# A change to a kernel

A Trainium2 kernel in raw Bass. Each change is traced through the code before it is run; then its result is given, and at the end why.

## The inputs

From the reference program:

~~~python
D_MODEL = 1024
BATCH = 1
SEQ = 256
DEPTH = 2
DEC_BATCH = 1
DEC_SEQ = 1024
PAST_LEN = 128
HEAD_DIM = 64
D_MIX = D_MODEL
D_DIL = 3 * D_MIX // 8
D_NA = D_MIX // 4
D_CONV = D_MIX - D_DIL - D_NA
N_DIL_HEADS = D_DIL // HEAD_DIM
N_NA_HEADS = D_NA // HEAD_DIM
D_IN = 3 * D_MIX
CONV_WIDTH = 3
DIL_BRANCHES = ((128, 1), (512, 4), (2048, 16))
DIL_BLOCK = 128
GRID_W = 64
NA_ROWS = 8
NA_COLS = 16
NA_COL_BLOCK = 16
NA_KEY_COLS = 32
ROPE_THETA = 10000.0
D_FF = -(-8 * D_MODEL // (3 * 256)) * 256
RMS_EPS = 1e-6
kernel_name = 'hybrid_bidir_conv_dilated_natten_encoder'
_drawn_inputs = setup_inputs
def setup_inputs(seed: int = 0) -> dict:
    key = jax.random.key(seed)
    ks = jax.random.split(key, 14)
    nrm = lambda k, shape, scale: jax.random.normal(k, shape, jnp.float32) * scale
    gain = lambda k: 1.0 + 0.05 * jax.random.normal(k, (DEPTH, D_MODEL), jnp.float32)
    return {
        'x_prompt': nrm(ks[0], (BATCH, SEQ, D_MODEL), 1.0),
        'x_sample': nrm(ks[1], (DEC_BATCH, DEC_SEQ, D_MODEL), 1.0),
        'g_pre_mix': gain(ks[2]),
        'w_in': nrm(ks[3], (DEPTH, D_MODEL, D_IN), D_MODEL ** -0.5),
        'conv_w': nrm(ks[4], (DEPTH, CONV_WIDTH, D_CONV), CONV_WIDTH ** -0.5),
        'rpb': nrm(ks[5], (DEPTH, N_NA_HEADS, 2 * NA_ROWS - 1, 2 * NA_COLS - 1), 0.2),
        'w_out': nrm(ks[6], (DEPTH, D_MIX, D_MODEL), D_MIX ** -0.5),
        'g_post_mix': gain(ks[7]),
        'g_pre_ffn': gain(ks[8]),
        'w_gate': nrm(ks[9], (DEPTH, D_MODEL, D_FF), D_MODEL ** -0.5),
        'w_up': nrm(ks[10], (DEPTH, D_MODEL, D_FF), D_MODEL ** -0.5),
        'w_down': nrm(ks[11], (DEPTH, D_FF, D_MODEL), D_FF ** -0.5),
        'g_post_ffn': gain(ks[12]),
    }
def setup_inputs(seed=0):
    import zlib
    import numpy as np
    out = dict(_drawn_inputs(seed))
    spreads = {}
    factors = {}
    for name, (base, spread) in spreads.items():
        noise = np.random.default_rng([zlib.crc32(name.encode()), seed]).standard_normal(out[name].shape)
        drawn = base * np.exp(spread * noise) if base else spread * noise
        out[name] = __import__('jax').numpy.asarray(drawn.astype(out[name].dtype))
    for name, factor in factors.items():
        out[name] = (out[name] * factor).astype(out[name].dtype)
    return out
~~~

## The kernel

This version passes the check below. Parts that the changes do not touch are left out, as marked.

~~~python
from contextlib import ExitStack
import numpy as np
import concourse.bass as bass
from concourse import mybir
F32 = mybir.dt.float32
F32R = mybir.dt.float32r
ALU = mybir.AluOpType
ACT = mybir.ActivationFunctionType
P = 128
DEPTH = 2
D = 1024
KT = D // P
S_SAMPLE, S_PROMPT = 1024, 256
T = S_SAMPLE + S_PROMPT
CHUNKS = ((0, 512), (512, 512), (1024, 256))
NCH = len(CHUNKS)
# ... lines 17 to 35 left out
        return 4, 4
    return i - 2, 5
NA_UNITS = [(i, h) + na_keys(i) for i in range(TILES) for h in range(2)]
def quads(nkt):
    return [(a, min(4, nkt - a)) for a in range(0, nkt, 4)]
N_DQ = sum(len(quads(u[3])) for u in DIL_UNITS)
N_NQ = sum(len(quads(u[3])) for u in NA_UNITS)
NU = len(DIL_UNITS)
LAST = 4
MIXED_ORDER = (0, 1, 2, 3, 5, 6, 7, LAST)
ATT = dict(scored=NU, masked=NU, exped=NU, pv=NU, o_tmp=NU, recip=NU, y=NU, yt=TILES, yb=TILES,
           yout=1, vt=3, vh=3, vl=3, stack_hi=6, stack_lo=6)
UPDATE = dict(sq=48, part=42, sumd=6, rooted=6, rstd=6, joined=24, z=48, xh=24, xl=24)
PER = {
    "layer0": dict(gains=1, gmix=1, tab=1, trip=1, unit=3, gained=3),
    "dil": dict(trip=2, unit=6, gained=6, group=18, tp=N_DQ, pth=N_DQ, ptl=N_DQ, swap=8, cell=16,
                cw=1, cout=1, gated=2, convolved=2, **ATT),
    "na": dict(trip=1, unit=3, gained=3, group=9, tp=N_NQ, pth=N_NQ, ptl=N_NQ, cell=5, bias_in=4,
               **ATT),
    "out": dict(trip=7, unit=21, group=24, mload=6, mlast=3, mhi=24, mlo=24, **UPDATE),
    "ffn0": dict(cleared=1, unit=1, gained=1, group=3, gate=3, sig=3, sgr=3),
    "ffn": dict(trip=2, unit=6, gained=4, group=36, gate=6, sig=6, sgr=6, h=6, hh=6, hl=6),
    "ffn1": dict(unit=5, gained=3, group=33, gate=3, sig=3, sgr=3, h=6, hh=6, hl=6),
    "upd": dict(trip=2, **UPDATE),
}
COUNT = {"layer0": 1, "dil": 3, "na": 2, "out": 1, "ffn0": 1, "ffn": 10, "ffn1": 1, "upd": 1}
FIRST = dict(group=9, gained=1, drained=6, lo=3, cell=1, yout=1, cout=1, sq=24, part=21, sumd=3, rooted=3,
             rstd=3, xh=24, xl=24)
# ... lines 64 to 69 stand in the diff
    for c in range(NCH):
        for nb in range(KT):
            order.append(("y", c, nb))
            if c:
# ... lines 74 to 81 stand in the diff
        added = [e for e in order if e[2]]
        self.add = {e: n for n, e in enumerate(added)}
    def last_add(self, kind, c):
        return self.add[kind, c, KT - 1] + 1
SQ_OUT, SQ_UPD = Squares(squares_out()), Squares(squares_upd())
SQ_IN = Squares([("x", c, k) for c in range(NCH) for k in range(KT)])
EVENT = {("y", c): 2 * c for c in range(NCH)} | {("x", c): 2 * c + 1 for c in range(NCH)}
EVENT_IN = {("x", c): c for c in range(NCH)}
START = dict.fromkeys(("sq", "part", "sumd", "rooted", "rstd", "xh", "xl"), 0)
class At:
    def __init__(self, layer):
        self.base = {}
        self.names = {k for p in PER.values() for k in p} | set(SAME)
        for k in self.names:
            per = sum(PER[s].get(SAME.get(k, k), 0) * COUNT[s] for s in ORDER)
            self.base[k] = layer * per + FIRST.get(k, 0)
    def __getitem__(self, k):
        return self.base[k]
    def step(self, section, times=1):
        for k in self.names:
            self.base[k] = self.base[k] + times * PER[section].get(SAME.get(k, k), 0)
    def after(self, section, times=1):
        return self.body(section, times)
    def body(self, section, it):
        new = At.__new__(At)
        new.names = self.names
        new.base = {k: self.base[k] + it * PER[section].get(SAME.get(k, k), 0)
# ... lines 109 to 126 left out
def build(nc, x, w_in, w_out, w_gate, w_up, w_down, gains, conv_w, rpb, tables, small, mixed, out):
    with ExitStack() as ctx:
        at = [SCRATCH]
# ... lines 130 to 134 left out
        XH = place("XH", [P, KT, T], F32R)
        XL = place("XL", [P, KT, T], F32R)
        X = place("X", [P, KT, T], offset=at[0] - KT * T * 4)
        RS = place("RS", [P, T])
        RAW = [place(f"RAW{s}", [P, KT, P]) for s in range(3)]
        WH, WL = [], []
        for s in range(4):
            WH.append(place(f"WH{s}", [P, KT, P], F32R))
            WL.append(place(f"WL{s}", [P, KT, P], F32R))
# ... lines 144 to 159 left out
        KL = [place(f"KL{h}", [P, T], F32R) for h in range(2)]
# ... lines 161 to 174 left out
        PTL = [place("PTL0", [P, 2, 4, P], F32R, offset=w3 + 4096),
               place("PTL1", [P, 2, 4, P], F32R, offset=tab - 4096)]
        at[0] = base
# ... lines 178 to 181 left out
        RT = place("RT", [P, 512])
# ... lines 183 to 188 left out
        at[0] = past_norms
        ACC = place("ACC", [P, KT, T])
        past_acc = at[0]
        HH = [place(f"HH{j}", [P, T], F32R) for j in range(2)]
        HL = [place(f"HL{j}", [P, T], F32R) for j in range(2)]
# ... lines 194 to 198 left out
        PS = ctx.enter_context(nc.psum_tensor("PS", [P, 8, 512], F32))
        def sem(name):
            return ctx.enter_context(nc.semaphore(name))
# ... lines 202 to 215 left out
        s_lo = sem("lo")
        s_group = sem("group")
        s_drained = sem("drained")
# ... lines 219 to 225 left out
        s_joined = sem("joined")
# ... lines 227 to 259 left out
        s_hl = sem("hl")
        s_cleared = sem("cleared")
# ... lines 262 to 274 left out
        def _(sp):
# ... lines 276 to 278 left out
            def load(at, k, matrix, L, col, ring=0, apart=False):
                slot = (ring + k) % 3
                sp.wait_ge(s_lo, at["lo"] + (k - 2))
# ... lines 282 to 286 left out
            def load_down(at, k, L, row):
                slot = (1 + k) % 3
                sp.wait_ge(s_lo, at["lo"] + (k - 2))
# ... lines 290 to 292 left out
            with sp.Fori(0, DEPTH) as L:
# ... lines 294 to 334 left out
                for c, (t0, n) in enumerate(CHUNKS):
# ... lines 336 to 365 left out
                at.step("upd")
# ... lines 367 to 372 left out
        def _(pool):
# ... lines 374 to 383 left out
            def low(at, k, slot_w, ring=0):
                slot = (ring + k) % 3
                pool.wait_ge(s_hi, at["hi"] + (k + 1))
                nc.gpsimd.tensor_tensor(WL[slot_w][:, :, :], RAW[slot][:, :, :],
                                        WH[slot_w][:, :, :].bitcast(F32), ALU.subtract) \
                    .then_inc(s_lo, 1)
            def add_square(at, order, event, kind, c, i):
                if i == 0:
                    return
                n = CHUNKS[c][1]
                k = order.add[kind, c, i]
                pool.wait_ge(s_sq, at["sq"] + (order.sq[kind, c, i] + 1))
                if i > 1:
                    pool.wait_ge(s_part, at["part"] + (order.add[kind, c, i - 1] + 1))
                nc.gpsimd.tensor_tensor(SSUM[kind][:, 0:n], SSUM[kind][:, 0:n], SQ[:, k % 2, 0:n],
                                        ALU.add).then_inc(s_part, 1)
            def join(c, used):
                t0, n = CHUNKS[c]
                for k in range(KT):
                    pool.wait_ge(s_group, used)
                    nc.gpsimd.tensor_tensor(X[:, k, t0:t0 + n],
                                            XL[:, k, t0:t0 + n].bitcast(F32),
                                            XH[:, k, t0:t0 + n].bitcast(F32), ALU.add) \
                        .then_inc(s_joined, 1)
            pool.sem_inc(s_lo, 3)
            pool.sem_inc(s_gained, 1)
            for kind, c, i in SQ_IN.sq:
                add_square(START, SQ_IN, EVENT_IN, kind, c, i)
            with pool.Fori(0, DEPTH) as L:
# ... lines 413 to 419 left out
                with pool.Fori(0, 3) as j:
# ... lines 421 to 428 left out
                    for k, (t0, n, o) in enumerate(CONV_PARTS):
                        pool.wait_ge(s_drained, b["drained"] + 15)
# ... lines 431 to 435 left out
                    for t0, n, o in CONV_PARTS:
                        pool.wait_ge(s_drained, b["drained"] + 18)
# ... lines 438 to 449 left out
                for c in range(NCH):
                    join(c, at["group"])
# ... lines 452 to 457 left out
                for c in range(NCH):
                    for nb in range(KT):
                        add_square(at, SQ_OUT, EVENT, "y", c, nb)
                        unit_low(8 * c + nb + 3)
                        for k in STEPS[nb] if c else ():
                            if k < KT:
                                add_square(at, SQ_OUT, EVENT, "x", c - 1, k)
                for k in range(KT):
                    add_square(at, SQ_OUT, EVENT, "x", NCH - 1, k)
                at.step("out")
                def scaled_gate(at, i, c):
                    t0, n = CHUNKS[c]
                    pool.wait_ge(s_sig, at["sig"] + (i + 1))
                    nc.gpsimd.tensor_tensor(SG[:, t0:t0 + n], SG[:, t0:t0 + n], RS[:, t0:t0 + n],
                                            ALU.mult).then_inc(s_sgr, 1)
                for c in range(NCH):
                    scaled_gate(at, c, c)
                at.step("ffn0")
                with pool.Fori(0, 10) as j:
                    b = at.body("ffn", j)
                    for k, w in ((0, 1), (1, 0), (2, 1)):
                        gain(b, k, k, 2, ring=1)
                        low(b, k, w, ring=1)
                    for c in range(NCH):
                        scaled_gate(b, c, c)
                    gain(b, 3, 3, 2, ring=1)
                    low(b, 3, 0, ring=1)
                    low(b, 4, 2, ring=1)
                    low(b, 5, 3, ring=1)
                    for c in range(NCH):
                        scaled_gate(b, 3 + c, c)
                at.step("ffn", 10)
                for k, w in ((0, 1), (1, 0), (2, 1)):
                    gain(at, k, k, 2, ring=1)
                    low(at, k, w, ring=1)
                for c in range(NCH):
                    scaled_gate(at, c, c)
                low(at, 3, 2, ring=1)
                low(at, 4, 3, ring=1)
# ... lines 497 to 504 stand in the diff
        def _(act):
            def high(at, k, slot_w, free, gained=None, ring=0):
                slot = (ring + k) % 3
                if gained is None:
                    act.wait_ge(loads[slot], 16 * (at["trip"] + ((ring + k) // 3 + 1)))
                else:
                    act.wait_ge(s_gained, at["gained"] + (gained + 1))
                act.wait_ge(s_group, at["group"] + free)
                nc.scalar.activation(WH[slot_w][:, :, :], RAW[slot][:, :, :], ACT.Copy) \
                    .then_inc(s_hi, 1)
            def square(at, order, event, src, kind, c, i):
                n = CHUNKS[c][1]
                if i == 0:
                    if (kind, c - 1) in event:
                        act.wait_ge(s_sumd, at["sumd"] + (event[kind, c - 1] + 1))
                    elif at is not START:
                        act.wait_ge(s_sumd, at["sumd"])
                    dst = SSUM[kind][:, 0:n]
                else:
                    k = order.add[kind, c, i]
                    if k >= 2:
                        act.wait_ge(s_part, at["part"] + (k - 1))
                    elif at is not START:
                        act.wait_ge(s_part, at["part"])
                    dst = SQ[:, k % 2, 0:n]
                nc.scalar.activation(dst, src, ACT.Square).then_inc(s_sq, 1)
            def root(at, event, n):
                act.wait_ge(s_sumd, at["sumd"] + (event + 1))
                if event or at is not START:
                    act.wait_ge(s_rstd, at["rstd"] + event)
                nc.scalar.activation(RT[:, 0:n], PS[:, SUM_BANK, 0:n], ACT.Sqrt, scale=1.0 / D,
                                     bias=EPSC[:, 0:1]).then_inc(s_rooted, 1)
            def new_high(at, order, Y, t_y, c, i):
                t0, n = CHUNKS[c]
                act.wait_ge(s_z, at["z"] + 16 * c + 2 * (i + 1))
                nc.scalar.activation(XH[:, i, t0:t0 + n], Y[:, i, t_y:t_y + n], ACT.Copy) \
                    .then_inc(s_xh, 1)
                square(at, order, EVENT, Y[:, i, t_y:t_y + n], "x", c, i)
            act.wait_ge(s_started, 1)
            for c, (t0, n) in enumerate(CHUNKS):
                for i in range(KT):
                    act.wait_ge(s_turned, 8 * c + i + 1)
                    nc.scalar.activation(XH[:, i, t0:t0 + n], PS[:, XBANKS[i % 4], 0:n], ACT.Copy) \
                        .then_inc(s_xh, 1)
                    square(START, SQ_IN, EVENT_IN, PS[:, XBANKS[i % 4], 0:n], "x", c, i)
                root(START, c, n)
# ... lines 551 to 562 left out
            def swap_halves(b, src, group, cell):
                act.wait_ge(s_drained, b["drained"] + group)
# ... lines 565 to 569 left out
            def split_v(b, parts):
                for g in parts:
                    bank, a, n = VBANKS[g]
                    act.wait_ge(s_vt, b["vt"] + (g + 1))
                    ps = PS[:, bank, 0:n * P].rearrange("p (t h d) -> p t h d", h=2, d=HD)
                    nc.scalar.activation(V[:, a:a + n, :, 0:HD], ps, ACT.Copy).then_inc(s_vh, 1)
            def attention(b, units, banks, beside):
# ... lines 577 to 583 left out
                def o_low(u):
# ... lines 585 to 588 left out
                    nc.scalar.activation(OT[:, u % 2, :], PS[:, banks[u % 2], HD:P],
                                         ACT.Copy, scale=RC[:, u % 4:u % 4 + 1]) \
                        .then_inc(s_o_tmp, 1)
                def y_block(i):
# ... lines 593 to 595 left out
                    nc.scalar.activation(YB[:, i * P:(i + 1) * P],
                                         PS[:, banks[1], 0:P], ACT.Copy) \
# ... lines 598 to 601 left out
                for u in range(NU + 2):
                    if u < NU:
                        for g, (a, n) in enumerate(quads(units[u][3])):
# ... lines 605 to 607 left out
                            nc.scalar.activation(
                                PTH[u % 2][:, g, 0:n, :].rearrange("p t q -> p (t q)"),
                                PS[:, 4 + g, 0:n * P], ACT.Copy).then_inc(s_pth, 1)
# ... lines 611 to 621 left out
            with act.Fori(0, DEPTH) as L:
# ... lines 623 to 645 left out
                with act.Fori(0, 2) as j:
                    b = at.body("na", j)
                    split_k(b, lambda: act.wait_ge(s_drained, b["drained"] + 3))
                    split_q(b, lambda: act.wait_ge(s_drained, b["drained"] + 6))
# ... lines 650 to 661 left out
                def mixed_high(c):
                    t0, n = CHUNKS[c]
                    act.wait_ge(s_mload, 16 * (at["mload"] + 2 * (c + 1)))
                    act.wait_ge(s_group, at["group"] + 8 * c)
# ... lines 666 to 671 left out
                for c, (t0, n) in enumerate(CHUNKS):
                    for nb in range(KT):
                        act.wait_ge(s_drained, at["drained"] + (8 * c + nb + 1))
                        square(at, SQ_OUT, EVENT, YO[c % 2][:, nb, 0:n], "y", c, nb)
                        if nb == KT - 1 and c + 1 < NCH:
                            mixed_high(c + 1)
                        unit_high(8 * c + nb + 3)
                        if c and nb == 0:
                            root(at, EVENT["y", c - 1], CHUNKS[c - 1][1])
                        for k in STEPS[nb] if c else ():
                            if k < KT:
                                new_high(at, SQ_OUT, YO[(c - 1) % 2], 0, c - 1, k)
                    if c:
                        root(at, EVENT["x", c - 1], CHUNKS[c - 1][1])
                root(at, EVENT["y", 2], CHUNKS[2][1])
                for k in range(KT):
                    new_high(at, SQ_OUT, YO[0], 0, 2, k)
                root(at, EVENT["x", 2], CHUNKS[2][1])
                at.step("out")
                def silu(at, i, c):
                    t0, n = CHUNKS[c]
# ... lines 693 to 695 left out
                def hidden_high(at, i, t, c):
                    t0, n = CHUNKS[c]
                    act.wait_ge(s_h, at["h"] + (i + 1))
                    nc.scalar.activation(HH[t][:, t0:t0 + n], HT[:, i % 2, 0:n], ACT.Copy) \
                        .then_inc(s_hh, 1)
                for c in range(NCH):
                    silu(at, c, c)
                at.step("ffn0")
                with act.Fori(0, 10) as j:
                    b = at.body("ffn", j)
                    high(b, 0, 1, -27, gained=0, ring=1)
                    high(b, 1, 0, -24, gained=1, ring=1)
                    for c in range(NCH):
                        hidden_high(b, c, 0, c)
                    high(b, 2, 1, 3, gained=2, ring=1)
                    for c in range(NCH):
                        silu(b, c, c)
                    high(b, 3, 0, 6, gained=3, ring=1)
                    high(b, 4, 2, 0, ring=1)
                    high(b, 5, 3, 0, ring=1)
                    for c in range(NCH):
                        hidden_high(b, 3 + c, 1, c)
                    for c in range(NCH):
                        silu(b, 3 + c, c)
                at.step("ffn", 10)
                high(at, 0, 1, -27, gained=0, ring=1)
                high(at, 1, 0, -24, gained=1, ring=1)
                for c in range(NCH):
                    hidden_high(at, c, 0, c)
                high(at, 2, 1, 3, gained=2, ring=1)
                for c in range(NCH):
                    silu(at, c, c)
                high(at, 3, 2, 0, ring=1)
                high(at, 4, 3, 0, ring=1)
                for c in range(NCH):
                    hidden_high(at, 3 + c, 1, c)
# ... lines 732 to 739 stand in the diff
                            root(at, EVENT["x", c], n)
                    else:
                        act.wait_ge(s_drained, at["drained"] + (8 * c + i + 1 - 24))
                        square(at, SQ_UPD, EVENT, ACC[:, i, t0:t0 + n], "y", c, i)
                at.step("upd")
            for i in range(TILES):
                act.wait_ge(s_zt, 2 * i + 2)
                if i >= 2:
                    act.wait_ge(zouts[i % 2], 16 * (i // 2))
                nc.scalar.activation(ZO[:, i % 2, 0:512], PS[:, (2 * i) % 4, :], ACT.Copy) \
                    .then_inc(s_zo, 1)
                nc.scalar.activation(ZO[:, i % 2, 512:1024], PS[:, (2 * i + 1) % 4, :], ACT.Copy) \
                    .then_inc(s_zo, 1)
        @block.vector
        def _(dve):
            def scale_out(b, g, dst, t0, n, bank, factor=None):
                dve.wait_ge(s_group, b["group"] + (g + 1))
                if factor is None:
                    ins = nc.vector.tensor_tensor(dst, PS[:, bank, 0:n], RS[:, t0:t0 + n], ALU.mult)
                else:
                    ins = nc.vector.scalar_tensor_tensor(dst, PS[:, bank, 0:n], factor,
                                                         RS[:, t0:t0 + n], ALU.mult, ALU.mult)
                return ins
            def drain_unit(b, k, dst, factor=None):
                for c, (t0, n) in enumerate(CHUNKS):
                    scale_out(b, 3 * k + c, dst[:, t0:t0 + n], t0, n, QKV_BANKS[k][c], factor) \
                        .then_inc(s_drained, 1)
            def rope(b, X, block, factor):
                dve.wait_ge(s_tab, 16 * (b["tab"]))
                dve.wait_ge(s_swap, b["swap"] + 4 * (block + 1))
                dve.wait_ge(s_drained, b["drained"] + 3 * (block + 1))
                for Z, col in ((X, 1920), (TC, 1920 + 1024)):
# ... lines 772 to 776 left out
                nc.vector.tensor_tensor(X[:, 0:T], X[:, 0:T], TC[:, 0:T], ALU.add).then_inc(s_cell, 1)
# ... lines 778 to 792 left out
            def split_v(b):
                for g, (bank, a, n) in enumerate(VBANKS):
                    dve.wait_ge(s_vh, b["vh"] + (g + 1))
                    ps = PS[:, bank, 0:n * P].rearrange("p (t h d) -> p t h d", h=2, d=HD)
# ... lines 797 to 799 left out
            def attention(b, units, banks, table, beside=None):
                starts = quad_starts(units)
                def mask(u):
# ... lines 803 to 807 left out
                    ps = PS[:, 2 * (u % 2):2 * (u % 2) + 2, :].rearrange("p b n -> p (b n)")
                    nc.vector.tensor_tensor_reduce(PR[:, u % 2, 0:nkt * P], ps[:, 0:nkt * P],
                                                   table(i, h, nkt), -1.0, 3e38, ALU.add, ALU.min,
                                                   NM[:, u % 4:u % 4 + 1]).then_inc(s_masked, 1)
                def normalise(u):
# ... lines 813 to 816 left out
                    nc.vector.scalar_tensor_tensor(YN[:, i % 2, h * HD:h * HD + HD],
                                                   PS[:, banks[u % 2], 0:HD],
                                                   RC[:, u % 4:u % 4 + 1], OT[:, u % 2, :],
                                                   ALU.mult, ALU.add).then_inc(s_y, 1)
# ... lines 821 to 823 left out
                for u in range(NU + 1):
                    if beside is not None:
                        beside(u)
                    if u < NU:
                        for g, (a, n) in enumerate(quads(units[u][3])):
                            dve.wait_ge(s_pth, b["pth"] + (starts[u] + g + 1))
                            high = PTH[u % 2][:, g, 0:n, :].rearrange("p t q -> p (t q)")
                            nc.vector.tensor_tensor(
                                PTL[u % 2][:, g, 0:n, :].rearrange("p t q -> p (t q)"),
                                PS[:, 4 + g, 0:n * P], high.bitcast(F32), ALU.subtract) \
# ... lines 834 to 842 left out
            def one_over(at, event, dst):
                dve.wait_ge(s_rooted, at["rooted"] + (event + 1))
                nc.vector.reciprocal(dst, RT[:, 0:dst.shape[1]]).then_inc(s_rstd, 1)
            def step(at, Y, t_y, c, k, which):
                t0, n = CHUNKS[c]
                if k == 0:
                    dve.wait_ge(s_rstd, at["rstd"] + (EVENT["y", c] + 1))
                if k < KT:
                    z = Y[:, k, t_y:t_y + n]
                    nz = at["z"] + (16 * c + 2 * k)
                    nc.vector.scalar_tensor_tensor(z, z, GL[:, which * KT - KT + k:which * KT - KT + k + 1],
                                                   RT[:, 0:n], ALU.mult, ALU.mult).then_inc(s_z, 1)
                    dve.wait_ge(s_joined, at["joined"] + (8 * c + k + 1))
                    dve.wait_ge(s_z, nz + 1)
                    nc.vector.tensor_tensor(z, z, X[:, k, t0:t0 + n], ALU.add) \
                        .then_inc(s_z, 1)
                if k:
                    i = k - 1
                    dve.wait_ge(s_xh, at["xh"] + (8 * c + i + 1))
                    nc.vector.tensor_tensor(XL[:, i, t0:t0 + n], Y[:, i, t_y:t_y + n],
                                            XH[:, i, t0:t0 + n].bitcast(F32), ALU.subtract) \
                        .then_inc(s_xl, 1)
            nc.vector.memset(EPSC[:, :], EPS).then_inc(s_started, 1)
            nc.vector.memset(GP[:, KT:], 1.0).then_inc(s_started, 1)
            dve.sem_inc(s_drained, 6)
# ... lines 868 to 870 left out
            for c, (t0, n) in enumerate(CHUNKS):
                for i in range(KT):
                    dve.wait_ge(s_sq, 8 * c + i + 1)
                    nc.vector.tensor_tensor(XL[:, i, t0:t0 + n], PS[:, XBANKS[i % 4], 0:n],
                                            XH[:, i, t0:t0 + n].bitcast(F32), ALU.subtract) \
                        .then_inc(s_xl, 1)
                one_over(START, c, RS[:, t0:t0 + n])
# ... lines 878 to 886 left out
            with dve.Fori(0, DEPTH) as L:
                at = At(L)
                at.step("layer0")
                with dve.Fori(0, 3) as j:
# ... lines 891 to 901 left out
                    def convolution(u):
                        if 2 <= u < 20 and u % 2 == 0:
                            g = u // 2 - 1
                            t0, n = CHUNKS[g % 3]
# ... lines 906 to 908 left out
                            scale_out(b, 9 + g, Z[:, t0:t0 + n], t0, n, 7).then_inc(s_drained, 1)
# ... lines 910 to 917 left out
                        if u in (17, 19):
                            tap = {17: 0, 19: 2}[u]
                            dve.wait_ge(s_cell, b["cell"] + (14 if tap == 0 else 15))
                            nc.vector.scalar_tensor_tensor(TA[:, 0:T + 1], TC[:, tap:tap + T + 1],
                                                           CW[:, tap:tap + 1], TA[:, 0:T + 1],
                                                           ALU.mult, ALU.add).then_inc(s_cell, 1)
                    attention(b, DIL_UNITS, DIL_OUT, dil_table, convolution)
                at.step("dil", 3)
                with dve.Fori(0, 2) as j:
# ... lines 927 to 936 left out
                    nc.vector.tensor_tensor(e3, e3, cmask.unsqueeze(1).to_broadcast([P, 28, GRID_W]),
                                            ALU.add).then_inc(s_cell, 1)
# ... lines 939 to 947 left out
                for c, (t0, n) in enumerate(CHUNKS):
# ... lines 949 to 953 left out
                    for nb in range(KT):
                        dve.wait_ge(s_group, at["group"] + (8 * c + nb + 1))
                        if c == 2 and nb == 0:
                            dve.wait_ge(s_xl, at["xl"] + 8)
                        nc.vector.tensor_copy(YO[c % 2][:, nb, 0:n], PS[:, nb % 4, 0:n]) \
                            .then_inc(s_drained, 1)
                        if nb == 0:
                            if c == 2:
                                one_over(at, EVENT["x", 0], RS[:, 0:512])
                            if c:
                                one_over(at, EVENT["y", c - 1], RT[:, 0:CHUNKS[c - 1][1]])
                        for k in STEPS[nb] if c else ():
                            step(at, YO[(c - 1) % 2], 0, c - 1, k, 1)
                one_over(at, EVENT["x", 1], RS[:, 512:1024])
                one_over(at, EVENT["y", 2], RT[:, 0:CHUNKS[2][1]])
                for k in ALL_STEPS:
                    step(at, YO[0], 0, 2, k, 1)
                dve.wait_ge(s_xl, at["xl"] + 24)
                dve.wait_ge(s_sq, at["sq"] + 48)
                dve.wait_ge(s_rstd, at["rstd"] + 5)
                end_of_out = EVENT["x", 2]
                out_at = at.after("layer0", 0)
                at.step("out")
                def gate_out(at, g, i, c, bank, up_before):
                    t0, n = CHUNKS[c]
                    scale_out(at, g, SG[:, t0:t0 + n], t0, n, bank) \
                        .then_inc(s_gate, 1)
                    dve.wait_ge(s_gate, at["gate"] + (i + 1))
                    dve.sem_inc(s_drained, 1)
                def hidden_out(at, g, i, t, c, bank, sgr):
                    t0, n = CHUNKS[c]
                    dve.wait_ge(s_group, at["group"] + (g + 1))
                    dve.wait_ge(s_sgr, at["sgr"] + sgr)
                    if i >= 2:
                        dve.wait_ge(s_hl, at["hl"] + (i - 1))
                    nc.vector.tensor_tensor(HT[:, i % 2, 0:n], PS[:, bank, 0:n], SG[:, t0:t0 + n],
                                            ALU.mult).then_inc(s_h, 1)
                    dve.wait_ge(s_h, at["h"] + (i + 1))
                    dve.sem_inc(s_drained, 1)
                    dve.wait_ge(s_hh, at["hh"] + (i + 1))
# ... lines 994 to 1010 stand in the diff
                        dve.wait_ge(s_rstd, at["rstd"])
                    gate_out(at, c, c, c, c, None)
                nc.vector.memset(ACC[:, :, :], 0.0).then_inc(s_cleared, 1)
                at.step("ffn0")
                with dve.Fori(0, 10) as j:
                    b = at.body("ffn", j)
                    for c in range(NCH):
                        hidden_out(b, c, c, 0, c, 3 + c, c - 2)
                    for c in range(NCH):
                        gate_out(b, 3 + c, c, c, c, None)
                    for c in range(NCH):
                        hidden_out(b, 6 + c, 3 + c, 1, c, 3 + c, c + 1)
                    for c in range(NCH):
                        gate_out(b, 9 + c, 3 + c, c, c, None)
                    down_out(b, 12, at["cleared"])
                at.step("ffn", 10)
                for c in range(NCH):
                    hidden_out(at, c, c, 0, c, 3 + c, c - 2)
                for c in range(NCH):
                    gate_out(at, 3 + c, c, c, c, None)
# ... lines 1031 to 1042 stand in the diff
                one_over(upd, EVENT["x", 2], RS[:, 1024:T])
                dve.wait_ge(s_xl, upd["xl"] + 24)
                at.step("ffn1")
                at.step("upd")
        @block.tensor
        def _(pe):
            def products(out, wh, wl, xh, xl, first, last):
                nc.tensor.matmul(out, wh, xh, start=first, stop=False)
                nc.tensor.matmul(out, wh, xl, start=False, stop=False)
                return nc.tensor.matmul(out, wl, xh, start=False, stop=last)
            def group(at, slot_w, g, bank, c, back=3):
                t0, n = CHUNKS[c]
                pe.wait_ge(s_drained, at["drained"] + (g - back + 1))
                for t in range(KT):
                    last = products(PS[:, bank, 0:n], WH[slot_w][:, t, :],
                                    WL[slot_w][:, t, :], XH[:, t, t0:t0 + n],
                                    XL[:, t, t0:t0 + n], t == 0, t == KT - 1)
                last.then_inc(s_group, 1)
            def project(at, k, slot_w, g, banks, x_from=None, back=3):
                pe.wait_ge(s_lo, at["lo"] + (k + 1))
                for c in range(NCH):
                    if x_from is not None:
                        pe.wait_ge(s_xl, x_from + 8 * (c + 1))
                    group(at, slot_w, g + c, banks[c], c, back)
            def sum_partitions(at, order, event, kind, c):
                n = CHUNKS[c][1]
                pe.wait_ge(s_sq, at["sq"] + 1)
                pe.wait_ge(s_part, at["part"] + order.last_add(kind, c))
                if event[kind, c] or at is not START:
                    pe.wait_ge(s_rooted, at["rooted"] + event[kind, c])
                nc.tensor.matmul(PS[:, SUM_BANK, 0:n], ones, SSUM[kind][:, 0:n], start=True,
                                 stop=True).then_inc(s_sumd, 1)
            pe.sem_inc(s_group, 9)
            pe.wait_ge(s_consts, 16)
            pe.wait_ge(s_xin, 16 * TILES)
            for c, (t0, n) in enumerate(CHUNKS):
                for i in range(KT):
                    if 8 * c + i >= 4:
                        pe.wait_ge(s_xl, 8 * c + i - 3)
                    for j in range(n // P):
                        last = nc.tensor.transpose(PS[:, XBANKS[i % 4], j * P:(j + 1) * P],
                                                   XIN[:, t0 // P + j, i * P:(i + 1) * P], ident)
                    last.then_inc(s_turned, 1)
                sum_partitions(START, SQ_IN, EVENT_IN, "x", c)
            def turn_v(b):
                for g, (bank, a, n) in enumerate(VBANKS):
                    if g == 2:
                        pe.wait_ge(s_vl, b["vl"] + 1)
                    for j in range(n):
                        t = a + j
                        last = nc.tensor.transpose(PS[:, bank, j * P:(j + 1) * P],
                                                   TA[:, t * P:(t + 1) * P], ident)
                    last.then_inc(s_vt, 1)
            def attention(b, units, banks, beside=None):
                starts = quad_starts(units)
                def scores(u):
# ... lines 1099 to 1102 left out
                    for a, n in quads(nkt):
                        keys = slice((k0 + a) * P, (k0 + a + n) * P)
                        bank = PS[:, 2 * (u % 2) + a // 4, 0:n * P]
                        nc.tensor.matmul(bank, q, KH[h][:, keys], start=True, stop=False)
                        last = nc.tensor.matmul(bank, q, KL[h][:, keys], start=False, stop=True)
                    last.then_inc(s_scored, 1)
                def turn(u):
# ... lines 1110 to 1113 left out
                    for g, (a, n) in enumerate(quads(nkt)):
                        for j in range(n):
                            last = nc.tensor.transpose(
                                PS[:, 4 + g, j * P:(j + 1) * P],
                                PR[:, u % 2, (a + j) * P:(a + j + 1) * P], ident)
                        last.then_inc(s_tp, 1)
                def values(u):
# ... lines 1121 to 1126 left out
                    o = PS[:, banks[u % 2], 0:P]
                    for g, (a, n) in enumerate(quads(nkt)):
                        pe.wait_ge(s_ptl, b["ptl"] + (starts[u] + g + 1))
                        for j in range(n):
                            v = V[:, k0 + a + j, h, :]
                            nc.tensor.matmul(o, PTH[u % 2][:, g, j, :], v, start=a + j == 0, stop=False)
                            last = nc.tensor.matmul(o, PTL[u % 2][:, g, j, :], v, start=False,
                                                    stop=a + j == nkt - 1)
                    last.then_inc(s_pv, 1)
                def turn_y(i):
                    pe.wait_ge(s_y, b["y"] + (2 * i + 2))
                    nc.tensor.transpose(PS[:, banks[1], 0:P], YN[:, i % 2, :], ident).then_inc(s_yt, 1)
                pe.wait_ge(s_stack_lo, b["stack_lo"] + 6)
                pe.wait_ge(s_drained, b["drained"] + 9)
# ... lines 1141 to 1143 left out
                for u in range(NU):
                    turn(u)
# ... lines 1146 to 1159 left out
            with pe.Fori(0, DEPTH) as L:
                at = At(L)
                at.step("layer0")
                with pe.Fori(0, 3) as j:
# ... lines 1164 to 1166 left out
                    def convolution(u, part):
# ... lines 1168 to 1170 left out
                        k, c = divmod(g, 3)
                        t0, n = CHUNKS[c]
                        if u % 2 == 0 and part == 0:
                            if c == 0:
                                pe.wait_ge(s_lo, b["lo"] + (1 + k))
                            pe.wait_ge(s_drained, b["drained"] + (9 + g))
                        for t in range(4 * (u % 2) + 2 * part, 4 * (u % 2) + 2 * part + 2):
                            last = products(PS[:, 7, 0:n], WH[k][:, t, :], WL[k][:, t, :],
                                            XH[:, t, t0:t0 + n], XL[:, t, t0:t0 + n], t == 0,
                                            t == KT - 1)
                        if u % 2 and part == 1:
                            last.then_inc(s_group, 1)
# ... lines 1183 to 1186 left out
                    for k in range(3):
                        project(b, k - 3, k, 3 * k, QKV_BANKS[k], None, 6)
                    attention(b, NA_UNITS, NA_OUT)
                at.step("na", 2)
                for c, (t0, n) in enumerate(CHUNKS):
                    for nb in range(KT):
                        u = 8 * c + nb
                        pe.wait_ge(s_lo, at["lo"] + (u - 3 + 1))
                        pe.wait_ge(s_drained, at["drained"] + (u - 3 + 1))
                        for k, t in enumerate(MIXED_ORDER):
                            if nb == 0:
                                pe.wait_ge(s_mlo, at["mlo"] + (8 * c + k + 1))
                            last = products(PS[:, nb % 4, 0:n], WH[u % 3][:, t, :],
                                            WL[u % 3][:, t, :], MH[:, t, 0:n], ML[:, t, 0:n],
                                            k == 0, k == KT - 1)
                        last.then_inc(s_group, 1)
                        if c and nb == 0:
                            sum_partitions(at, SQ_OUT, EVENT, "y", c - 1)
                    if c:
                        sum_partitions(at, SQ_OUT, EVENT, "x", c - 1)
                ffn = at.after("out")
                pe.wait_ge(s_lo, ffn["lo"] + 1)
                group(ffn, 0, 0, 0, 0)
                sum_partitions(at, SQ_OUT, EVENT, "y", 2)
                group(ffn, 0, 1, 1, 1)
                pe.wait_ge(s_xl, ffn["xl"])
                group(ffn, 0, 2, 2, 2)
# ... lines 1214 to 1232 stand in the diff
                    project(b, 1, 0, 3, (0, 1, 2))
                    project(b, 2, 1, 6, (3, 4, 5))
                    project(b, 3, 0, 9, (0, 1, 2))
                    down(b, 4, 12, 3)
                at.step("ffn", 10)
                project(at, 0, 1, 0, (3, 4, 5))
# ... lines 1239 to 1247 stand in the diff
                    sum_partitions(upd, SQ_UPD, EVENT, "x", c)
                at.step("ffn1")
                at.step("upd")
            end = At(DEPTH)
            pe.wait_ge(s_xl, end["xl"])
            for i in range(TILES):
                for half in range(2):
                    k = 2 * i + half
                    if k >= 4:
                        pe.wait_ge(s_zo, k - 3)
                    for j in range(4):
                        last = nc.tensor.transpose(PS[:, k % 4, j * P:(j + 1) * P],
                                                   ACC[:, 4 * half + j, i * P:(i + 1) * P], ident)
                    last.then_inc(s_zt, 1)
VBANKS = ((6, 0, 4), (7, 4, 4), (6, 8, 2))
DIL_OUT, NA_OUT = (6, 6), (6, 7)
XBANKS = (3, 5, 6, 7)
QKV_BANKS = ((0, 1, 2), (3, 4, 5), (0, 1, 2))
SUM_BANK = 4
CONV_PARTS = ((0, S_SAMPLE, 1), (S_SAMPLE, S_PROMPT, S_SAMPLE + 2))
def quad_starts(units):
    starts = [0]
    for u in units:
        starts.append(starts[-1] + len(quads(u[3])))
    return starts
def kernel(x_prompt, x_sample, g_pre_mix, w_in, conv_w, rpb, w_out, g_post_mix,
           g_pre_ffn, w_gate, w_up, w_down, g_post_ffn):
# ... lines 1275 to 1289 left out
    args = [nc.dram_tensor(k, v.shape, F32, kind="ExternalInput").ap() for k, v in arrays.items()]
    mixed = nc.dram_tensor("mixed", [KT, P, T], F32, kind="Internal").ap()
    out = nc.dram_tensor("out", [T, D], F32, kind="ExternalOutput").ap()
# ... lines 1293 to 1296 left out
~~~

## The check

Each version is built for the chip and then run in the instruction-level simulator with its race detector on. The run must end, and the outputs must be finite and agree with the reference within bounds. A version can fail by a data race, a semaphore race, a deadlock, NaN or inf, wrong values, a read of memory that it has not written, or a refusal by the build. The simulator fills memory that was never written with NaN and refuses most reads of bytes that still belong to an earlier tile.

## Change 1, to the kernel above

~~~diff
--- before.py
+++ after.py
@@ -64,6 +64,7 @@
 SAME = {"hi": "unit", "lo": "unit", "drained": "group"}
 ORDER = list(PER)
 STEPS = ((), (0, 1), (2, 3), (4, 5), (6,), (7,), (8,), ())
+EARLY = 3
 ALL_STEPS = tuple(range(KT + 1))
 def squares_out():
     order = []
@@ -74,8 +75,11 @@
                 order += [("x", c - 1, k) for k in STEPS[nb] if k < KT]
     return order + [("x", NCH - 1, k) for k in range(KT)]
 def squares_upd():
-    return [(kind, c, k) for kind, c in (("y", 0), ("y", 1), ("x", 0), ("y", 2), ("x", 1), ("x", 2))
-            for k in range(KT)]
+    order = [("y", 0, k) for k in range(KT)] + [("y", 1, k) for k in range(EARLY)]
+    for k in range(EARLY, KT):
+        order += [("y", 1, k), ("x", 0, k - EARLY)]
+    order += [("x", 0, k) for k in range(KT - EARLY, KT)]
+    return order + [(kind, c, k) for kind, c in (("y", 2), ("x", 1), ("x", 2)) for k in range(KT)]
 class Squares:
     def __init__(self, order):
         self.sq = {e: n for n, e in enumerate(order)}
@@ -497,8 +501,11 @@
                 used = at["group"] + 9
                 at.step("ffn1")
                 for kind, c, i in SQ_UPD.sq:
-                    if kind == "y" and i == 0:
-                        join(c, used)
+                    if (kind, c, i) == ("y", 2, 0):
+                        pool.wait_ge(s_joined, at["joined"] + KT)
+                        join(1, used)
+                    if (kind, c, i) == ("x", 1, 0):
+                        join(2, used)
                     add_square(at, SQ_UPD, EVENT, kind, c, i)
                 at.step("upd")
         @block.scalar
@@ -732,8 +739,9 @@
                 at.step("ffn1")
                 for kind, c, i in SQ_UPD.sq:
                     t0, n = CHUNKS[c]
-                    if kind == "x" and i == 0:
-                        root(at, EVENT["y", c], n)
+                    if (kind, c, i) in (("y", 1, EARLY), ("y", 2, 0), ("x", 2, 0)):
+                        before = {("y", 1): 0, ("y", 2): 1, ("x", 2): 2}[kind, c]
+                        root(at, EVENT["y", before], CHUNKS[before][1])
                     if kind == "x":
                         new_high(at, SQ_UPD, ACC, t0, c, i)
                         if i == KT - 1:
@@ -994,17 +1002,16 @@
                     nc.vector.tensor_tensor(HL[t][:, t0:t0 + n], HT[:, i % 2, 0:n],
                                             HH[t][:, t0:t0 + n].bitcast(F32), ALU.subtract) \
                         .then_inc(s_hl, 1)
-                def down_out(at, g0, cleared, chunks=(0, 1, 2), turn=0):
-                    for c in chunks:
+                def down_out(at, g0, cleared, groups=range(3 * KT), turn=0):
+                    for g in groups:
+                        c, nb = divmod(g, KT)
                         t0, n = CHUNKS[c]
-                        for nb in range(KT):
-                            g = 8 * c + nb
-                            dve.wait_ge(s_group, at["group"] + (g0 + g + 1))
-                            if g == 0:
-                                dve.wait_ge(s_cleared, cleared)
-                            nc.vector.tensor_tensor(ACC[:, nb, t0:t0 + n], ACC[:, nb, t0:t0 + n],
-                                                    PS[:, 5 + (g + turn) % 3, 0:n], ALU.add) \
-                                .then_inc(s_drained, 1)
+                        dve.wait_ge(s_group, at["group"] + (g0 + g + 1))
+                        if g == 0:
+                            dve.wait_ge(s_cleared, cleared)
+                        nc.vector.tensor_tensor(ACC[:, nb, t0:t0 + n], ACC[:, nb, t0:t0 + n],
+                                                PS[:, 5 + (g + turn) % 3, 0:n], ALU.add) \
+                            .then_inc(s_drained, 1)
                 for c in range(NCH):
                     if c == 2:
                         one_over(out_at, end_of_out, RS[:, 1024:T])
@@ -1031,12 +1038,21 @@
                 for c in range(NCH):
                     hidden_out(at, 6 + c, 3 + c, 1, c, 3 + c, c + 1)
                 upd = at.after("ffn1")
-                for c in range(NCH):
+                for k in range(KT):
+                    down_out(at, 9, at["cleared"], (k,), 1)
+                    nc.vector.tensor_tensor(X[:, k, 0:512], XL[:, k, 0:512].bitcast(F32),
+                                            XH[:, k, 0:512].bitcast(F32), ALU.add) \
+                        .then_inc(s_joined, 1)
+                down_out(at, 9, at["cleared"], range(KT, KT + EARLY), 1)
+                one_over(upd, EVENT["y", 0], RT[:, 0:512])
+                for k in range(2 * KT - EARLY):
+                    down_out(at, 9, at["cleared"], (KT + EARLY + k,), 1)
+                    if k <= KT:
+                        step(upd, ACC, 0, 0, k, 3)
+                for c in (1, 2):
                     t0, n = CHUNKS[c]
-                    down_out(at, 9, at["cleared"], ((0, 1), (2,), ())[c], 1)
-                    if c:
-                        pt, pn = CHUNKS[c - 1]
-                        one_over(upd, EVENT["x", c - 1], RS[:, pt:pt + pn])
+                    pt, pn = CHUNKS[c - 1]
+                    one_over(upd, EVENT["x", c - 1], RS[:, pt:pt + pn])
                     one_over(upd, EVENT["y", c], RT[:, 0:n])
                     for k in ALL_STEPS:
                         step(upd, ACC, t0, c, k, 3)
@@ -1214,19 +1230,20 @@
                 sum_partitions(at, SQ_OUT, EVENT, "x", 2)
                 at.step("out")
                 at.step("ffn0")
-                def down(at, k, g0, hl, chunks=(0, 1, 2), turn=0):
-                    pe.wait_ge(s_lo, at["lo"] + (k + 2))
-                    for c in chunks:
+                def down(at, k, g0, hl, groups=range(3 * KT), turn=0):
+                    for g in groups:
+                        c, nb = divmod(g, KT)
                         t0, n = CHUNKS[c]
-                        pe.wait_ge(s_hl, at["hl"] + (hl + c + 1))
-                        for nb in range(KT):
-                            g = 8 * c + nb
-                            pe.wait_ge(s_drained, at["drained"] + (g0 + g - 3 + 1))
-                            for t in range(2):
-                                last = products(PS[:, 5 + (g + turn) % 3, 0:n], WH[2 + t][:, nb, :],
-                                                WL[2 + t][:, nb, :], HH[t][:, t0:t0 + n],
-                                                HL[t][:, t0:t0 + n], t == 0, t == 1)
-                            last.then_inc(s_group, 1)
+                        if g == 0:
+                            pe.wait_ge(s_lo, at["lo"] + (k + 2))
+                        if nb == 0:
+                            pe.wait_ge(s_hl, at["hl"] + (hl + c + 1))
+                        pe.wait_ge(s_drained, at["drained"] + (g0 + g - 3 + 1))
+                        for t in range(2):
+                            last = products(PS[:, 5 + (g + turn) % 3, 0:n], WH[2 + t][:, nb, :],
+                                            WL[2 + t][:, nb, :], HH[t][:, t0:t0 + n],
+                                            HL[t][:, t0:t0 + n], t == 0, t == 1)
+                        last.then_inc(s_group, 1)
                 with pe.Fori(0, 10) as j:
                     b = at.body("ffn", j)
                     project(b, 0, 1, 0, (3, 4, 5))
@@ -1239,9 +1256,9 @@
                 project(at, 1, 0, 3, (0, 1, 2))
                 project(at, 2, 1, 6, (3, 4, 5))
                 upd = at.after("ffn1")
-                down(at, 3, 9, 3, (0, 1), 1)
+                down(at, 3, 9, 3, range(KT + EARLY), 1)
                 sum_partitions(upd, SQ_UPD, EVENT, "y", 0)
-                down(at, 3, 9, 3, (2,), 1)
+                down(at, 3, 9, 3, range(KT + EARLY, 3 * KT), 1)
                 sum_partitions(upd, SQ_UPD, EVENT, "x", 0)
                 for c in (1, 2):
                     sum_partitions(upd, SQ_UPD, EVENT, "y", c)
~~~

### Trace

1. The diff, hunk by hunk.
 - `EARLY = 3` is a new constant.
 - `squares_upd` interleaves y1 squares 3..7 with x0 squares 0..4. This affects `s_sq`, `s_part`, the `SQ` slots and `SSUM`.
 - Pool loses `join(0)`. `join(1)` moves to ("y",2,0) behind a wait on `s_joined`, and `join(2)` moves to ("x",1,0).
 - ScalarE moves root(y0) to ("y",1,3) and root(y1) to ("y",2,0); root(y2) stays at ("x",2,0). These write `RT` and read bank 4.
 - `down_out` takes group numbers.
 - VectorE joins chunk 0 itself into `X`, then mixes groups 11..23 with steps 0..8.
 - `down` on TensorE takes group numbers, and its calls split at group 11 instead of 16.

2. Rewritten loops. The default `range(24)` with `divmod(g, 8)` gives the old c, nb and g. `down` waits on `s_lo` at g 0, and on `s_hl` at g = 0, 8 and 16. In the tail, the first call takes 0..10 and meets both `s_lo` and the hl waits for chunks 0 and 1. The second takes 11..23 and meets the chunk 2 wait at 16. VectorE covers 0..7, 8..10, then 11+k for k = 0..12, which ends at 23. The totals match.

3. Does the VectorE join overwrite data TensorE still reads? `X` sits at `at[0] - KT*T*4`, right after `XL` is placed, so it shares `XL`'s bytes. The gate and up products read `XL` in groups 0..8. Pool's old guard was `at["group"] + 9`. VectorE reaches the first join after `down_out` waits for group + 9 + 0 + 1 = 10, which is stronger. The operands are SBUF and fp32 by bitcast, and output equals the first input element for element. Nothing is read too late.

4. Are `XL` and `XH` complete for VectorE? The out section ends with `wait_ge(s_xl, at["xl"] + 24)`, and each `XL` write followed a wait on `s_xh`. The later read `z + X[:, k]` waits for joined + k + 1, which VectorE's own joins supply. Visibility therefore rests on a semaphore rather than on queue order, as the Trainium skill demands for a same-engine read after write (VectorE: DVE Perf Modes).

5. `s_joined` now has two incrementers. Can a Pool increment satisfy a wait meant for VectorE's? Pool waits for at + 8 before join(1), so values 1..8 are VectorE's and 9..24 are Pool's. In the next layer's out section Pool adds 24, and VectorE's step c=2, k=7 waits for 24 before it can reach its own new joins. Pool's own earlier increments precede those, and Pool's wait for 8 covers VectorE's. The two sources never overlap.

6. The square lists. y0 has add indices 0..6; y1 i=1,2 have 7,8; (y,1,3) is 9; (x,0,0) is not an add; (y,1,4) is 10; (x,0,1) is 11. For (y,1,3), ScalarE waits for part + 8, so add 7, the last user of slot 1, is done. (x,0,1) waits for part + 10, covering add 9. Pool for i > 1 waits for the same chain's previous add, and for i = 1 it waits for a later `s_sq`, which covers the direct write to `SSUM`. `SSUM["y"]` is reused at (y,1,0) after sumd + 1, and at (y,2,0) after sumd + 3. `SSUM["x"]` at (x,1,0) waits for sumd + 2. The lists hold 48 squares and 42 adds, agreeing with UPDATE.

7. Event order. TensorE sums y0, x0, y1, x1, y2, x2. ScalarE roots y0 at (y,1,3), x0 after (x,0,7), y1 at (y,2,0), x1 after (x,1,7), y2 at (x,2,0), x2 last. VectorE inverts y0, then x0, y1, x1, y2 in the c loop, and x2 after. All are in EVENT order 0..5. Could root(x0) overwrite `RT` while step 7 reads it? Its sum needs all x0 squares, which wait on `s_z` from steps 0..7. That orders the write.

8. Does bank 4 collide in the earlier sum(y0)? Its last product was gate/up group 7, read by `hidden_out`, which raises `s_drained` only after `s_h` is complete. Down group 10 on TensorE waited for drained + 9 + 10 - 2 = 17, well past it. The down products use banks 5..7. The next sums wait for `s_rooted`. No bank is shared at the wrong moment.

9. Deadlock trace, start. sum(y0) needs y0 squares, which need groups 0..7 drained. VectorE drains 0..10 with only the joins between. (y,1,0) waits for sumd + 1, issued after group 10, whose own wait needs groups only up to 7. ScalarE squares y1 0..2 and roots y0. VectorE, having drained 10, passes `one_over`.

10. Deadlock trace, middle. At trip k=0 VectorE drains group 11 and runs step 0, giving z + 2. ScalarE squares (y,1,3), needing group 11, then makes `XH` 0. At trip m, step m waits for xh + m, the item (x,0,m-1), which follows (y,1,m+2) and group 10 + m; VectorE has already drained 11 + m. At m=5 that is group 15, with 16 drained. Trip 8 waits for xh + 8, with z + 16 already given. Trips 9..12 only drain. TensorE's groups depend on drains three behind. The cycle does not form.

11. Deadlock trace, end. sum(x0) follows group 23 and the x0 adds. ScalarE then needs root(y1): TensorE's sum(y1) needs rooted + 2 and the y1 adds, both earlier. `RT` for y1 also needs rstd + 2 from VectorE's `one_over` of x0, which needs only rooted + 2. Pool's join(1) stands after the x0 adds and feeds c=1 steps. join(2) comes at (x,1,0), before the x1 adds that join nothing. y2 squares need group 23. root(y2) needs rstd + 4 from x1's inversion, which VectorE issues before waiting for y2. All close.

12. In-place `ACC` updates between drains. Step k scales `ACC[:, k, 0:512]` that group k wrote and the y0 square read. rooted + 1 lies behind sum(y0), which lies behind all y0 squares through `s_sq` and `s_part`. Groups 11..23 write chunks 1 and 2 only. For c=1 and 2, `s_rooted` covers groups 8..23 through ScalarE's drained waits.

13. `X` against `XL` in step. Writing `XL[:, i]` destroys `X[:, i]`, but waits for xh + i + 1, which follows z + 2(i+1), the increment of the add that read `X`. ScalarE's write of `XH` chunk 0 follows the same z, hence the join's read. The remaining products use `HH` and `HL`, not `XH`. `RS` 0:512 is rewritten only after all hidden products, whose sgr waits cover Pool's reads of it.

14. Weighing. The riskiest new access is VectorE's in-place write of `X` over `XL`; it is closed by `dve.wait_ge(s_group, at["group"] + (g0 + g + 1))` with g0 = 9. The riskiest shared counter, `s_joined`, is closed by Pool's wait for KT. Placements of `SQ`, `SSUM` and `GL` are in unprinted lines, but their users keep the same section. No failure follows from the printed code, so the forecast is a pass.

Verdict before the run: it passes the check (chance of passing: 90 in 100).

### Result

The version passed the check.

## Why change 1 passed

A near version deadlocked:

~~~text
DeadlockException: Deadlock detected!
simulate(): machine quiescent with 18 timeline(s) still parked — deadlock:
  Core 0: DVE waits for ACT, ACT waits for DVE.
  The program has branches, so an instruction said to be still to come may never run.
  Core 0: DVE is stuck at I-6210 (Reciprocal, kernel.py:853): rooted (Sem122) is 9 and must be >= 10. ACT I-3110 (Activation, kernel.py:542) adds 1 on each pass of its loop, and ACT is stuck in that loop at I-3770; 11 more instructions would add to it.
  Core 0: ACT is stuck at I-3770 (RegisterAlu, just before kernel.py:537): drained (Sem116) is 485 and must be >= 486. DVE I-4206 (TensorTensor, kernel.py:766) adds 1 on each pass of its
~~~

From that version to this one:

~~~diff
--- before.py
+++ after.py
@@ -740,6 +740,6 @@
                 for kind, c, i in SQ_UPD.sq:
                     t0, n = CHUNKS[c]
-                    if (kind, c, i) in (("x", 0, 0), ("y", 2, 0), ("x", 2, 0)):
-                        before = {("x", 0): 0, ("y", 2): 1, ("x", 2): 2}[kind, c]
+                    if (kind, c, i) in (("y", 1, EARLY), ("y", 2, 0), ("x", 2, 0)):
+                        before = {("y", 1): 0, ("y", 2): 1, ("x", 2): 2}[kind, c]
                         root(at, EVENT["y", before], CHUNKS[before][1])
                     if kind == "x":
~~~

The tightest place is where ScalarE issues the y0 root. VectorE drains down groups 0 to 10 (`down_out(..., range(KT, KT + EARLY), 1)`) and then runs `one_over(upd, EVENT["y", 0], ...)`, which waits for `s_rooted` before group 11 is drained. So ScalarE must issue that root before any wait that needs group 11.

In `SQ_UPD` the entry after ("y", 1, 2) is ("y", 1, 3), and ("x", 0, 0) comes one later. The square of ("y", 1, 3) waits for `at["drained"] + (8 * c + i + 1 - 24)`, which is the drain of down group 11. Testing for `("y", 1, EARLY)` puts `root` ahead of that square.

The near version tested for ("x", 0, 0), so the root stood behind the square. Its message fits: `rooted` is 9 and must be >= 10 at the Reciprocal, while `drained` is 485 and must be >= 486 on ScalarE, one short. Each engine holds the step the other needs. The message names the semaphores but not the group; that it is group 11 comes from the code.

The deciding rule is the code's own: each engine passes its waits in program order, so the root must precede the first square that needs a drain VectorE issues after the reciprocal. The message confirms the cycle.

On a chip. No chip run of this version is shown, and a pass in the simulator leaves that open.

The trace in hindsight. The forecast was right. Steps 9 and 10 decided it: ScalarE squares y1 blocks 0 to 2, roots y0, and only then squares ("y", 1, 3), which needs group 11. VectorE has drained 0 to 10 by its reciprocal. Recounted, the two ends fit with nothing to spare, and the near run shows one entry later closes the cycle. The run settles the doubt about later roots and sums in step 11, and that the `X` over `XL` write and the shared `s_joined` raise no race in the simulator. Step 14 rated the `X` write as riskiest, whereas the near run points at the place of the root. It also leaned on unprinted placements of `SQ`, `SSUM` and `GL`.

To carry over. When a change interleaves two chains over engines that wait on each other, find the last item each engine finishes before its blocking wait, and check that the partner issues the matching instruction before its first wait for the next item.
